# A change to a kernel

A Trainium2 kernel in raw Bass. Each change is traced through the code before it is run; then its result is given, and at the end why.

## The inputs

From the reference program:

~~~python
D_MODEL = 1024
BATCH = 1
SEQ = 512
DEPTH = 2
N_META = 16
ROPE_THETA = 500000.0
EPS = 1e-6
Q_BLOCK = 128
CHUNK = 128
NEG = -1e30
MLA_HEADS = 8
MLA_NOPE = 64
MLA_ROPE = 32
MLA_QK = MLA_NOPE + MLA_ROPE
MLA_V = 64
MLA_Q_RANK = 384
MLA_KV_RANK = 256
SSD_HEADS = 8
SSD_HEAD_DIM = 64
SSD_INNER = SSD_HEADS * SSD_HEAD_DIM
SSD_GROUPS = 2
SSD_STATE = 64
SSD_CONV = 5
SSD_CONV_CH = SSD_INNER + 2 * SSD_GROUPS * SSD_STATE
DIFF_HEADS = 4
DIFF_QK = 64
DIFF_V = 2 * DIFF_QK
DIFF_ROPE = DIFF_QK // 4
MLSTM_HEADS = 4
MLSTM_QK = 64
MLSTM_V = 128
D_MIX = MLA_HEADS * MLA_V + SSD_INNER + DIFF_HEADS * DIFF_V + MLSTM_HEADS * MLSTM_V
D_FF = -(-8 * D_MODEL // (3 * 256)) * 256
IN_COLS = sum(IN_SPLITS)
kernel_name = 'hybrid_mla_ssd_diff_mlstm_encoder'
~~~

The reference program's inputs, by name, type and shape:

~~~text
x: float32 [1, 512, 1024]
meta_tokens: float32 [16, 1024]
attn_norm_g: float32 [2, 1024]
w_in: float32 [2, 1024, 5056]
mla_q_norm_g: float32 [2, 384]
mla_kv_norm_g: float32 [2, 256]
mla_w_uq: float32 [2, 384, 768]
mla_w_ukv: float32 [2, 256, 1024]
mla_q_head_g: float32 [2, 96]
mla_k_head_g: float32 [2, 96]
mla_out_g: float32 [2, 512]
ssd_conv_w: float32 [2, 5, 768]
ssd_conv_b: float32 [2, 768]
ssd_dt_bias: float32 [2, 2, 8]
ssd_a_log: float32 [2, 2, 8]
ssd_d: float32 [2, 8]
ssd_norm_g: float32 [2, 512]
diff_q_head_g: float32 [2, 64]
diff_k_head_g: float32 [2, 64]
diff_lambda: float32 [2, 4, 64]
diff_out_g: float32 [2, 128]
mlstm_i_bias: float32 [2, 2, 4]
mlstm_f_bias: float32 [2, 2, 4]
mlstm_out_g: float32 [2, 128]
w_out: float32 [2, 2048, 1024]
ffn_norm_g: float32 [2, 1024]
w_ffn_in: float32 [2, 1024, 5632]
w_ffn_out: float32 [2, 2816, 1024]
~~~

## The kernel

This version passes the check below. Parts that the changes do not touch are left out, as marked.

~~~python
from contextlib import ExitStack
import numpy as np
import concourse.bass as bass
from concourse import mybir
FP32 = mybir.dt.float32
FP32R = mybir.dt.float32r
BF16 = mybir.dt.bfloat16
ALU = mybir.AluOpType
ACT = mybir.ActivationFunctionType
AX = mybir.AxisListType
DEPTH, D_MODEL, N_META, SEQ = 2, 1024, 16, 512
EPS, NEG = 1e-6, -1e30
P = 128
T = N_META + SEQ
HALF = T // 2
KD = D_MODEL // P
TILES = [(i * P, min(P, T - i * P)) for i in range(-(-T // P))]
NT = len(TILES)
WIDE = NT * P
MLA_H, MLA_NOPE, MLA_ROPE, MLA_V = 8, 64, 32, 64
MLA_QK = MLA_NOPE + MLA_ROPE
MLA_ROWS = MLA_NOPE + 48
Q_RANK, KV_RANK = 384, 256
SSD_H, SSD_P, SSD_G, SSD_N, TAPS = 8, 64, 2, 64, 5
DIFF_H, DIFF_QK, DIFF_V, DIFF_ROPE = 4, 64, 128, 16
ML_H, ML_QK, ML_V = 4, 64, 128
D_FF = 2816
KF = D_FF // P
KM = 16
XS, BM, CM, MISC, ZT, MO, DQ, DK, MQ, MK, MV, CQ, CKV, DV = 0, 4, 5, 6, 7, 11, 15, 19, 23, 25, 27, 31, 34, 36
N_IN = 40
G_TWO, G_SSD, G_ML = 7, 15, 27
TILE_AT = [*range(0, DQ), *range(MQ, CQ), *range(DQ, MQ), *range(CQ, N_IN)]
POS = {t: s for s, t in enumerate(TILE_AT)}
SLOT = KD * P
# ... lines 36 to 38 left out
N_SLOT = S_FOUT + 3 * KD
# ... lines 40 to 46 left out
PIECES = 4
TILE_ORDER = (2, 1, 3, 0, 4)
N_STATE = NT - 1
NDEC = 2 * SSD_H + 2 * ML_H
C_ML, C_DT, C_NM = 2 * SSD_H, NDEC, NDEC + 2 * SSD_H
NCOL = C_NM + 2 * ML_H
NVC = NDEC + NCOL
V_COL, C_COL, M_COL = 0, NDEC, NDEC + C_NM
Q_ROWS, K_SSD, K_ML = 32, 10, 20
# ... lines 56 to 60 left out
    at, out = 0, {}
# ... lines 62 to 68 left out
PARAM, N_PARAM = layout([("attn_g", KD), ("ffn_g", KD), ("q_g", 3), ("kv_g", 2), ("qh_g", 1), ("kh_g", 1), ("mla_out_g", 4),
# ... lines 70 to 77 left out
N_TURN = N_ATT_M + DIFF_U
NORMS = (("z", 0, 4), ("d", 0, 1), ("d", 1, 1), ("d", 2, 1), ("d", 3, 1), ("q", 0, 3), ("d", 4, 1), ("d", 5, 1), ("kv", 0, 2),
# ... lines 80 to 96 stand in the diff
    for slot, what, k in jobs:
        out.setdefault(slot, []).append((what, k))
# ... lines 99 to 108 left out
ML_PLAN = plan([(44, "spread", 0), (45, "spread", 1), (52, "state", 0), (53, "spread", 2), (54, "state", 1), (55, "spread", 3), (56, "state", 2),
                (58, "state", 3)]
               + [(54 + 8 * n + at, what, n) for n in range(NT) for at, what in ((0, "weigh"), (3, "forward"), (6, "backward"))]
               + [(slot, "norm", j) for j, slot in enumerate(NORM_AT)]
               + [(slot - 2, "square", (j, 0)) for j, slot in enumerate(NORM_AT) if NORMS[j][2] == 1]
# ... lines 114 to 119 stand in the diff
TR_X, TR_MV, TR_OM, TR_DV = range(0, 4 * NT, NT)
class Signal:
    def __init__(self, sem, per):
        self.sem, self.per = sem, per
    def at(self, layer, k):
        return layer * self.per + k
def trunk(nc, x_t, w_stream, w_heads, params, consts, out):
    ctx = ExitStack()
    with ctx:
        def sb(name, shape, dtype=FP32):
            return ctx.enter_context(nc.sbuf_tensor(name, shape, dtype))
        def overlaid(name, shape, dtype, at):
            return nc.alloc_sbuf_tensor_at(name, shape, dtype, offset=at)
        def signal(name, per):
            return Signal(ctx.enter_context(nc.semaphore(name)), per)
        h = sb("h", [P, KD, T])
        proj_at = nc.sbuf_base
        proj = sb("proj", [P, N_IN * T])
# ... lines 138 to 144 left out
        w_head = overlaid("w_head", [P, 4, SLOT], FP32, parts_at)
# ... lines 146 to 150 left out
        sq = sb("sq", [P, 2, T])
        rstd = sb("rstd", [P, T])
        rstd2 = sb("rstd2", [P, T])
        ebuf = sb("ebuf", [P, 2, T])
        mbuf = sb("mbuf", [P, 2, WIDE])
        qh = sb("qh", [P, 2, WIDE])
# ... lines 157 to 167 left out
        par = sb("par", [P, DEPTH, N_PARAM])
        sums = sb("sums", [P, 4])
        negmax = sb("negmax", [P, 2])
        rowmax = sb("rowmax", [P, 2])
        rsum = sb("rsum", [P, 2])
        ea = sb("ea", [P, 1])
        lam_p = sb("lam_p", [P, 2, DIFF_QK])
        lam_s = sb("lam_s", [P, 2])
# ... lines 176 to 181 stand in the diff
        hs = sb("hs", [P, 4 * NT])
        pb = ctx.enter_context(nc.psum_tensor("pb", [P, 8, 512], FP32))
        def C(name, rows_=slice(0, P)):
            return con[rows_, CONST[name][0]:CONST[name][1]]
        def par_at(layer, name, i=0, n=1, rows_=slice(0, P)):
            a = PARAM[name][0] + i
            return par[rows_, layer, a:a + n]
        def tile_of(buf, k, a=0, b=T, rows_=slice(0, P)):
            return buf[rows_, k * T + a:k * T + b]
        def halves(ap):
            return ap.rearrange("p (a b) -> p a b", b=HALF)
        def pair(p, rows_=slice(0, P)):
            return pb[rows_, 2 * p:2 * p + 2, 0:HALF]
# ... lines 195 to 237 left out
        MIXED = [ZT + f for f in range(4)] + [MO + f for f in range(4)] + [CQ + f for f in range(4)] + [DV + f for f in range(4)]
# ... lines 239 to 247 left out
        def k_head(hd):
            return (kh[:, 0, :], kh[:, 1, :], tile_of(proj, CM))[hd % 3]
        def q_tiles(layer):
            return TILES if layer < DEPTH - 1 else [(N_META + i * P, P) for i in range(SEQ // P)]
        def n_q(layer):
            return len(q_tiles(layer))
# ... lines 254 to 261 left out
        def query_sums(layer, rows_=slice(0, P)):
# ... lines 263 to 283 left out
        def out_mla(hd):
            own, _ = head_rows(hd)
# ... lines 286 to 288 left out
        def dense_part(layer, u):
            if u < n_q(layer):
                return 0, value_part(u) if layer < DEPTH - 1 else ((0, 2), (2, 4), (4, 6), (6, 8))[u]
            hp, at = (u - 2) // n_q(layer), (u - 2) % n_q(layer)
# ... lines 293 to 297 left out
        def out_part(layer, i):
# ... lines 299 to 316 stand in the diff
                    value(k)
        def prepare(prep, layer, n):
            hd, i = n // n_q(layer), n % n_q(layer)
# ... lines 320 to 326 stand in the diff
                return 2 + (g + 1) % 2
            if G_SSD <= g < G_ML:
# ... lines 329 to 346 left out
        par_in = signal("par_in", 0)
# ... lines 348 to 350 left out
        head_in = [signal(f"head_in{s}", 1) for s in range(4)]
        lead_ready = signal("lead_ready", N_SLOT)
        split = signal("split", N_SLOT)
        mixed_lead = signal("mixed_lead", KM - 1)
        mixed = signal("mixed", KM)
# ... lines 356 to 364 left out
        sq_ready = signal("sq_ready", N_SQ)
        sq_used = signal("sq_used", N_SQ)
        rs_ready = signal("rs_ready", N_RS)
        log_ready = signal("log_ready", N_RS)
        rs_used = signal("rs_used", US_OD + DIFF_H)
# ... lines 370 to 378 left out
        rows_ready = signal("rows_ready", 1)
# ... lines 380 to 415 left out
        c_ps = signal("c_ps", N_STATE)
# ... lines 417 to 424 left out
        nd_scaled = signal("nd_scaled", 2 * NT)
# ... lines 426 to 432 stand in the diff
        osq = signal("osq", NT)
# ... lines 434 to 436 left out
        v_ps = signal("v_ps", NT)
# ... lines 438 to 445 stand in the diff
        r_ready = signal("r_ready", N_ATT_M + DIFF_U)
# ... lines 447 to 464 left out
        def _(sp):
            sp.dma_start(raw[:, 0, :], w_stream[0, :, :]).then_inc(loaded[0].sem, 16)
            sp.dma_start(par[:, 0, 0:KD], params[:, 0, 0:KD]).then_inc(gain_in.sem, 16)
            for k in range(KD):
                sp.dma_start(h[:, k, :], x_t[:, k, :]).then_inc(x_in[k].sem, 16)
# ... lines 470 to 475 stand in the diff
                l, s = r // N_RAW, r % N_RAW
                return (v_ps.sem, v_ps.at(l, NT)) if s == N_IN else (split.sem, split.at(l, s + 1 if s < N_IN else s))
# ... lines 478 to 480 left out
            for n in range(DEPTH * N_RAW):
                l, s = n // N_RAW, n % N_RAW
                if n < RAW:
                    continue
                sp.wait_ge(*released(n - RAW))
                sp.dma_start(raw[:, n % RAW, :], w_stream[streamed(n), :, :]).then_inc(loaded[n % RAW].sem, 16)
                if s == N_IN:
                    for c in (1, 0, 2, 3):
                        sp.wait_ge(w_used.sem, w_used.at(l, N_IN - 1 if c < 2 else N_IN))
                        sp.dma_start(w_head[:, c, :], w_heads[4 * l + c, :, :]).then_inc(head_in[c].sem, 16)
            for k in range(KD):
                sp.wait_ge(evac.sem, evac.at(DEPTH - 1, G_FOUT + k + 1))
                sp.dma_start(out[:, k, :], h[:, k, N_META:T]).then_inc(stored.sem, 16)
            sp.wait_ge(stored.sem, 16 * KD)
        @block.gpsimd
        def _(pool):
            def clear(s):
                for buf in ((), (), (mbuf[:, :, :], cols[:, :, :]), (), (v_tok[:, :],), (qh[:, :, :],), (o_tok[:, :, :], rows2))[s]:
                    nc.gpsimd.memset(buf, 0.0).then_inc(cleared.sem, 1)
            def rest(l, s):
# ... lines 501 to 503 left out
                nc.gpsimd.tensor_tensor(parts[:, n % PARTS, 1, :], w, parts[:, n % PARTS, 0, :].bitcast(FP32),
                                        ALU.subtract).then_inc(split.sem, 1)
            chained = [0]
            def link(ins):
                chained[0] += 1
# ... lines 509 to 516 stand in the diff
                link(nc.gpsimd.tensor_tensor(rstd[first, :], buf[second, :], C("sin_m", second), ALU.mult))
# ... lines 518 to 523 stand in the diff
                src = mixed_source(k)[:, cut]
                nc.gpsimd.tensor_scalar(lead, src, 1.0, None, ALU.mult).then_inc(mixed_lead.sem, 1)
                pool.wait_ge(mixed_lead.sem, mixed_lead.at(l, k + 1))
                nc.gpsimd.tensor_tensor(other, src, lead.bitcast(FP32), ALU.subtract).then_inc(mixed.sem, 1)
            def tables():
                pool.wait_ge(table_in.sem, 16)
                nc.gpsimd.tensor_copy(near[:, 0, :], C("ident"))
                nc.gpsimd.tensor_copy(near[:, 1, :], con[:, mask_at:mask_at + P])
                nc.gpsimd.tensor_copy(near[:, 2, :], con[:, mask_at + 5 * P:mask_at + 6 * P]).then_inc(near_ready.sem, 1)
            def permutations(l):
# ... lines 534 to 538 left out
                for table, own in ((perm_c, C("lin_rs")), (perm_2, lin2[:, :])):
                    to = by_quadrant(table)
# ... lines 541 to 544 left out
                to = perm_v.rearrange("p j (q r) -> p j q r", r=Q_ROWS)
# ... lines 546 to 549 left out
            def ssd_spread(l, k):
# ... lines 551 to 556 left out
                buf = mbuf if k % 2 else ebuf
# ... lines 558 to 614 left out
            def ml_sum(l, n):
# ... lines 616 to 618 left out
                nc.gpsimd.tensor_tensor(o, o, kh[:, 1, 0:4 * (ML_V + 1)].rearrange("p (h v) -> p h v", v=ML_V + 1)[:, :, 0:ML_V],
                                        ALU.add).then_inc(o_ready.sem, 1)
            def cosines(l, j):
                t = NORMS[j][1]
                pool.wait_ge(swapped.sem, swapped.at(l, t + 1))
                nc.gpsimd.tensor_tensor(tile_of(proj, DQ + t), tile_of(proj, DQ + t), C("cos_d"), ALU.mult).then_inc(qcos.sem, 1)
            def ml_job(l, what, n):
                if what == "spread":
                    ml_spread(l, n)
                elif what == "backward":
# ... lines 629 to 634 stand in the diff
                    if l == 0 and s < 7:
                        clear(s)
                    if l == 0 and s == 3:
                        tables()
                    if s == MISC + 2:
                        permutations(l)
                    if MO + 1 <= s < MO + 5:
                        f = s - MO - 1
                        pool.wait_ge(o_tanh.sem, o_tanh.at(l, f + 1))
                        nc.gpsimd.tensor_scalar(tile_of(proj, MO + f), tile_of(proj, MO + f), 0.5, 0.5,
                                                ALU.mult, ALU.add).then_inc(o_sig.sem, 1)
# ... lines 646 to 653 left out
                pool.wait_ge(roped.sem, roped.at(l, 8))
                link(nc.gpsimd.memset(rstd[64:96, :], 0.0))
                link(nc.gpsimd.memset(v_parts[:, NT - 1, :].bitcast(FP32), 0.0))
# ... lines 657 to 675 stand in the diff
                        pool.wait_ge(rs_used.sem, rs_used.at(l, US_OA + 1))
                        for k in range(KD, KD + 4):
                            mixed_split(l, k)
                    if S_OUT1 + 4 <= s < S_OUT2 - 1:
                        f = s - S_OUT1 - 4
                        pool.wait_ge(rs_used.sem, rs_used.at(l, US_OD + f + 1))
                        mixed_split(l, KD + 4 + f)
        @block.tensor
        def _(pe):
            def product(p, lhs_t, rhs, start, stop, rows_=slice(0, P)):
                for a in range(2):
                    last = nc.tensor.matmul(pb[rows_, 2 * p + a, 0:HALF], lhs_t, rhs[:, a * HALF:(a + 1) * HALF],
                                            start=start, stop=stop)
                return last
            def norm_sum(l, s0, n, p, rows_=slice(0, P), ones="ones"):
                for k in range(n):
                    pe.wait_ge(sq_ready.sem, sq_ready.at(l, s0 + k + 1))
                    product(p, C(ones, rows_), sq[rows_, (s0 + k) % 2, :], k == 0, k == n - 1).then_inc(sq_used.sem, 1)
            def added_norm_sum(l, s0, n, p):
                pe.wait_ge(sq_used.sem, sq_used.at(l, s0 + n - 1))
                product(p, C("ones"), sq[:, (s0 + n - 1) % 2, :], True, True).then_inc(sq_used.sem, 1)
            def residual_sum(l, count):
                pe.wait_ge(added.sem, added.at(l, count * KD))
                product(0, C("ones"), rstd2, True, True).then_inc(res_sum.sem, 1)
# ... lines 700 to 971 left out
            for l in range(DEPTH):
# ... lines 973 to 1011 left out
                pe.wait_ge(rs_used.sem, rs_used.at(l, 11))
                def v_product(i):
# ... lines 1014 to 1016 left out
                    for c in range(2):
# ... lines 1018 to 1031 stand in the diff
                        pe.wait_ge(head_in[1 + hd // UQ_HEADS].sem, 16 * (l + 1))
                    if stage in (0, 1):
                        w = w_head[:, 1 + hd // UQ_HEADS, :]
                        o = (hd % UQ_HEADS) * 3 * MLA_ROWS
                        for c in ((0,), (1, 2))[stage]:
                            last = product(p, w[:, o + c * MLA_ROWS:o + (c + 1) * MLA_ROWS], tile_of(proj, CQ + c), c == 0, c == 2, rws)
                        if stage == 1:
# ... lines 1039 to 1057 stand in the diff
                    pe.wait_ge(p_ready.sem, p_ready.at(l, n_att_m(l) + 2 * u))
                    a, w = q_tiles(l)[i]
                    for b in range(2):
                        for m in range(2):
                            r = slice(64 * m, 64 * m + 64)
                            last = nc.tensor.matmul(pb[0:w, 2 * m + b, 0:HALF], tile_of(proj, DQ + hp, a, a + w, r),
                                                    tile_of(proj, DK + hp, b * HALF, (b + 1) * HALF, r), start=True, stop=True)
                            if b == 1:
                                last.then_inc(s_ps.sem, 1)
# ... lines 1067 to 1080 left out
                def attend(m):
                    pe.wait_ge(pt_rest.sem, pt_rest.at(l, (m + 1) * n_ev(l)))
                    for j in range(NT):
                        lead, rest = tile_of(proj_r, PT_LEAD + j), tile_of(proj_r, PT_REST + j)
                        if m < MLA_H:
                            both = v_parts[:, j, m * P:(m + 1) * P]
# ... lines 1087 to 1094 left out
                def mlstm_turned(i):
                    pe.wait_ge(oscaled.sem, oscaled.at(l, i + 1))
# ... lines 1097 to 1103 stand in the diff
                for n in range(n_att_m(l)):
                    hd, i = n // n_q(l), n % n_q(l)
# ... lines 1106 to 1112 stand in the diff
                    turn(n)
                    prepare(prep, l, n)
                    if hd + 2 >= MLA_H and out_part(l, i):
                        g = hd + 2 - MLA_H
                        pe.wait_ge(mixed.sem, mixed.at(l, KD))
# ... lines 1118 to 1172 left out
        def _(act):
            chained = [0]
            def link(ins):
                chained[0] += 1
                ins.then_inc(act_chain.sem, 1)
                act.wait_ge(act_chain.sem, chained[0])
            def square(l, s, src, rows_=slice(0, P)):
                act.wait_ge(sq_used.sem, sq_used.at(l, max(s - 1, 0)))
                dst = sq[rows_, s % 2, :]
# ... lines 1182 to 1206 left out
            def rsqrt(l, s, p, n, dst, rows_=slice(0, P)):
                root_log(l, s, p, n, dst, rows_)
                root_exp(dst, rows_)
# ... lines 1210 to 1221 left out
            def softmax(l, n):
# ... lines 1223 to 1230 left out
                to = ebuf if n < n_att_m(l) else maps_of(u)
# ... lines 1232 to 1236 left out
            def scaled_second(l, u):
                act.wait_ge(r_ready.sem, r_ready.at(l, n_att_m(l) + u + 1))
                second = maps_of(u)[:, 1, :]
# ... lines 1240 to 1249 left out
            def half_out(l, hd):
                own, across = head_rows(hd)
                act.wait_ge(o_ps.sem, o_ps.at(l, hd + 1))
                nc.scalar.activation(queried(l, out_mla(hd)), query_sums(l, across), ACT.Copy).then_inc(o_half.sem, 1)
# ... lines 1254 to 1256 left out
            def out_dif(l, hp):
                act.wait_ge(o_ps.sem, o_ps.at(l, MLA_H + hp + 1))
                nc.scalar.activation(queried(l, tile_of(proj, DV + hp)), query_sums(l), ACT.Copy).then_inc(o_evac.sem, 1)
                act.wait_ge(o_evac.sem, o_evac.at(l, MLA_H + hp + 1))
                square(l, SQ_O + hp, queried(l, tile_of(proj, DV + hp)))
            def log_dif(l, hp):
                act.wait_ge(rs_used.sem, rs_used.at(l, US_OD + hp))
                root_log(l, SQ_O + hp + 1, 3, DIFF_V, rstd2)
            def lead(l, s):
                l, s = l + s // N_SLOT, s % N_SLOT
                if l == DEPTH:
                    return
                n, r = l * N_SLOT + s, l * N_RAW + s + (s >= N_IN)
                act.wait_ge(loaded[r % RAW].sem, 16 * (r // RAW + 1))
# ... lines 1271 to 1277 stand in the diff
                act.wait_ge(tr_ready.sem, tr_ready.at(l, TR_X + i + 1))
# ... lines 1279 to 1281 left out
                nc.scalar.activation(x_tok[0:w, i, :], pb[0:w, turn_bank(TR_X + i), 0:512], ACT.Copy).then_inc(tr_evac.sem, 1)
            def b_token_major(l):
# ... lines 1284 to 1286 left out
                nc.scalar.activation(b_tok[0:w, NT - 1, :], pb[0:w, 3, 0:P], ACT.Copy).then_inc(b_ready.sem, 1)
# ... lines 1288 to 1356 left out
            def norm(l, j):
                what, _, n = NORMS[j]
                act.wait_ge(rs_used.sem, rs_used.at(l, j))
                rsqrt(l, SQ_OF[j] + n, 2, {"z": 512, "d": DIFF_QK, "q": Q_RANK, "kv": KV_RANK}[what], rstd2)
            def ml_job(l, what, n):
# ... lines 1362 to 1370 left out
                elif what == "out":
# ... lines 1372 to 1377 stand in the diff
            lead(0, 0)
            act.wait_ge(gain_in.sem, 16)
            act.wait_ge(eps_ready.sem, 1)
            for l in range(DEPTH):
# ... lines 1382 to 1434 left out
                for p in range(PIECES * (N_IN - G_SSD)):
                    if p % PIECES == 0 and G_SSD + p // PIECES + 1 < N_IN:
                        lead(l, G_SSD + p // PIECES + 1)
                    for what, n in SSD_PLAN.get(p, ()):
                        ssd_job(l, what, n)
# ... lines 1440 to 1456 stand in the diff
                    act.wait_ge(tails_zero.sem, tails_zero.at(l, 1))
                    dst = v_parts[0:w, i, :].rearrange("p (h b v) -> p h b v", h=MLA_H, b=2)[:, :, 0, :]
                    nc.scalar.activation(dst, pb[0:w, VALUE_BANK[i], 0:512].rearrange("p (h v) -> p h v", h=MLA_H),
# ... lines 1460 to 1466 stand in the diff
                    hd, i = n // n_q(l), n % n_q(l)
# ... lines 1468 to 1491 left out
                for i in range(NT):
                    w = TILES[i][1]
                    act.wait_ge(tr_ready.sem, tr_ready.at(l, TR_DV + i + 1))
                    dst = v_parts[0:w, i, :].rearrange("p (h b v) -> p h b v", h=DIFF_H, b=2)[:, :, 0, :]
# ... lines 1496 to 1537 left out
                    lead(l, S_FIN + 2 * j + 3)
                if l + 1 < DEPTH:
# ... lines 1540 to 1546 stand in the diff
                    lead(l, s)
                    k = s - S_FOUT - 4
                    if k >= 0 and k % 3 == 0 and l + 1 < DEPTH:
# ... lines 1550 to 1552 left out
        def _(dve):
            chained = [0]
            def link(ins):
                chained[0] += 1
                ins.then_inc(dve_chain.sem, 1)
                dve.wait_ge(dve_chain.sem, chained[0])
# ... lines 1559 to 1577 left out
            def mixed_split(l, k):
                cut = slice(N_META if l == DEPTH - 1 else 0, T)
                lead, rest = (ap[:, cut] for ap in mixed_parts(k))
                src = tile_of(proj, MIXED[k])[:, cut]
                link(nc.vector.tensor_copy(lead, src))
                nc.vector.tensor_tensor(rest, src, lead.bitcast(FP32), ALU.subtract).then_inc(mixed.sem, 1)
# ... lines 1584 to 1599 left out
            def conv(l, f):
                mid = TAPS // 2
                acc, src = tap_sums(f), tile_of(proj, f)
# ... lines 1603 to 1613 left out
            def normed(l, src, gain, rows_=slice(0, P), count=True):
                ins = nc.vector.scalar_tensor_tensor(out=src, in0=src, scalar=gain, in1=rstd2[rows_, :], op0=ALU.mult, op1=ALU.mult)
                return ins.then_inc(rs_used.sem, 1) if count else ins
# ... lines 1617 to 1834 left out
            def norm(l, j):
                what, t, n = NORMS[j]
                tile = {"z": ZT, "d": DQ, "q": CQ, "kv": CKV}[what] + t
                gain = {"z": "ssd_g", "d": "dq_g" if t < 4 else "dk_g", "q": "q_g", "kv": "kv_g"}[what]
# ... lines 1839 to 1845 left out
            def turned(l, j):
# ... lines 1847 to 1879 left out
            for l in range(DEPTH):
# ... lines 1881 to 1883 left out
                        add_square(l, 0, KD - 1)
# ... lines 1885 to 1891 stand in the diff
                    scale_out(l, g, tile_of(proj, g))
# ... lines 1893 to 1895 left out
                    if g == MISC:
                        dve.wait_ge(table_in.sem, 16)
                        dve.wait_ge(evac.sem, evac.at(l, MISC + 1))
                        nc.vector.tensor_scalar(ebuf[d24, 0, :], tile_of(proj, MISC, rows_=d24), par_at(l, "bias", rows_=d24),
                                                C("sign", d24), ALU.add, ALU.mult).then_inc(dec_u.sem, 1)
# ... lines 1901 to 1907 left out
                    if g == MISC + 2:
# ... lines 1909 to 1912 left out
                        dec, sp, ig = kh[d24, 0, :], mbuf[d24, 1, 0:T], rows2[d24, :]
# ... lines 1914 to 1950 left out
                def value_rest(i):
                    w = TILES[i][1]
                    dve.wait_ge(v_lead.sem, v_lead.at(l, VALUES.index(i) + 1))
# ... lines 1954 to 1975 stand in the diff
                                                              op0=ALU.mult, op1=ALU.mult)
# ... lines 1977 to 1983 stand in the diff
                for n in range(n_att_m(l)):
                    hd, i = n // n_q(l), n % n_q(l)
# ... lines 1986 to 2067 left out
    cq, ckv, kr, z = 0, 384, 640, 672
# ... lines 2069 to 2093 left out
        for hd in range(MLA_H):
# ... lines 2095 to 2109 left out
    def put(name, v, rows_=P):
# ... lines 2111 to 2169 left out
    sel, rs, ig, sp = (np.zeros((P, n), f) for n in (NDEC, NCOL, NCOL, NCOL))
    for r in range(NDEC):
        back = r // SSD_H if r < C_ML else (r - C_ML) // ML_H
# ... lines 2173 to 2201 left out
    got = np.asarray(r.results[0]["out_t"])
    return np.ascontiguousarray(got.transpose(2, 1, 0).reshape(1, SEQ, D_MODEL))
~~~

## The check

Each version is built for the chip and then run in the instruction-level simulator with its race detector on. The run must end, and the outputs must be finite and agree with the reference within bounds. A version can fail by a data race, a semaphore race, a deadlock, NaN or inf, wrong values, a read of memory that it has not written, or a refusal by the build. The simulator fills memory that was never written with NaN and refuses most reads of bytes that still belong to an earlier tile. The race detector takes semaphore waits and drains, with what follows from them, as order. Queue order serves between TensorE's matmuls and transposes, except in the row-tile case below; on another engine it does not order a compute instruction's write after an earlier compute instruction's read, whatever the distance. It also counts as data races, when nothing orders them, two engines on one PSUM bank and 32-partition quadrant, reads included; two matmuls from different row tiles of one tiling mode into one bank and quadrant; and two Pool instructions in which different Q7 cores both read or both write the same 16 partitions, the cores being counted from each operand's start partition. A wait on an engine's compute instruction covers its earlier compute instructions. Most reads of SBUF or PSUM bytes last written under another tensor's name are refused, padding included.

## Change 1, to the kernel above

~~~diff
--- before.py
+++ after.py
@@ -80,17 +80,19 @@
          ("d", 6, 1), ("d", 7, 1))
 SQ_OF = [sum(n for _, _, n in NORMS[:j]) for j in range(len(NORMS))]
 SQ_M = sum(n for _, _, n in NORMS)
-SQ_A = SQ_M + 2 * MLA_H
+N_PREP = MLA_H + MLA_H // 2
+SQ_A = SQ_M + N_PREP
 SQ_O = SQ_A + 4
 N_SQ = SQ_O + DIFF_H
 RS_A, RS_N, RS_M = 0, 1, 12
-RS_OA = RS_M + 2 * MLA_H
+RS_OA = RS_M + N_PREP
 RS_OD = RS_OA + 1
 RS_F = RS_OD + DIFF_H
 N_RS = RS_F + 1
-US_OA = 11 + 2 * MLA_H
+US_OA = 11 + N_PREP
 US_OD = US_OA + 1
-PREPS = [(0, 0), (0, 1), (1, 0), (1, 1)] + [(hd, side) for hd in range(2, MLA_H) for side in (1, 0)]
+PREPS = [(0, 0), (0, 1), (1, 0)] + [e for m in range(1, MLA_H // 2) for e in ((m, 1), (2 * m, 0), (2 * m + 1, 0))]
+KK, RSTD_K, ROPE_SUM = MQ, MQ + 1, MK
 PT_LEAD, PT_REST = 0, 26
 def plan(jobs):
     out = {}
@@ -114,6 +116,7 @@
                + [(slot, "square", (j, c)) for j, c, slot in ((0, 0, 53), (0, 1, 53), (0, 2, 54), (0, 3, 55), (5, 0, 75), (5, 1, 75), (5, 2, 76),
                                                               (8, 0, 85), (8, 1, 85))]
                + [(slot, "add", (j, c)) for j, c, slot in ((0, 1, 54), (0, 2, 55), (0, 3, 57), (5, 1, 75), (5, 2, 77), (8, 1, 86))]
+               + [(57, "rope_square", 0)] + [(61 + n, "rope", n) for n in range(5)]
                + [(slot, "out", n) for n, slot in enumerate(OUT_AT)]
                + [(95, "root", 0), (96, "scale", 0), (96, "scale", 1), (97, "scale", 2), (97, "scale", 3), (98, "root", 1), (99, "scale", 4)]
                + [(slot, "turned", j) for j, slot in TURNED_AT] + [(slot + 1, "roped", j) for j, slot in TURNED_AT])
@@ -176,6 +179,7 @@
         lam_e = sb("lam_e", [P, 2])
         neg_lam = sb("neg_lam", [P, 1])
         gain_d = sb("gain_d", [P, 1])
+        gain_k = sb("gain_k", [P, DEPTH, 2])
         eps = sb("eps", [P, 1])
         den = sb("den", [P, NT])
         den2 = sb("den2", [P, NT])
@@ -299,18 +303,20 @@
             if layer == DEPTH - 1:
                 return (None, (0, 3), (3, 6), (6, 8))[i]
             return (None, (0, 2), (2, 4), (4, 6), (6, 8))[i]
-        OPENING = (("p", 0, 0), ("p", 1, 0), ("t", 0, 0), ("p", 3, 0), ("t", 1, 0), ("p", 2, 0), ("v", 3, 0), ("t", 2, 0), ("p", 4, 0),
-                   ("p", 0, 1), ("p", 1, 1), ("t", 3, 0), ("t", 4, 0), ("v", 4, 0), ("p", 2, 1), ("p", 3, 1), ("v", 0, 0), ("v", 1, 0),
-                   ("p", 4, 1), ("v", 2, 0))
+        OPENING = (("r", 0, 0), ("p", 0, 0), ("p", 1, 0), ("t", 0, 0), ("p", 3, 0), ("t", 1, 0), ("p", 2, 0), ("v", 3, 0), ("t", 2, 0),
+                   ("p", 4, 0), ("p", 0, 1), ("p", 1, 1), ("t", 3, 0), ("t", 4, 0), ("v", 4, 0), ("p", 2, 1), ("v", 0, 0), ("v", 1, 0),
+                   ("v", 2, 0))
         VALUES = [k for what, k, _ in OPENING if what == "v"]
         VALUE_BANK = {3: 4, 4: 4, 0: 5, 1: 4, 2: 5}
         OUT_BANK = (4, 5, 5, 4, 5)
-        def prep_pair(hd, side):
-            return ((0, 1), (3, 1))[hd][side] if hd < 2 else 3
-        def opening(value, turned_out, prep):
-            for what, k, hd in OPENING:
+        def prep_pair(n, side):
+            return side if n == 0 else 3
+        def opening(value, turned_out, prep, rope_sum):
+            for what, k, n in OPENING:
                 if what == "p":
-                    prep(k, hd)
+                    prep(k, n)
+                elif what == "r":
+                    rope_sum()
                 elif what == "t":
                     turned_out(k)
                 else:
@@ -320,7 +326,10 @@
             if hd + 2 < MLA_H:
                 stages = ((), (3,), (4,), (0, 1), (2,)) if layer < DEPTH - 1 else ((3,), (4,), (0, 1), (2,))
                 for stage in stages[i]:
-                    prep(stage, hd + 2)
+                    if stage < 3:
+                        prep(stage, hd + 2)
+                    elif hd % 2 == 0:
+                        prep(stage, hd // 2 + 1)
         TURN, TAIL = 4, 5
         def bank_pair(g):
             if G_TWO <= g < G_SSD:
@@ -426,7 +435,7 @@
         o_ready = signal("o_ready", NT)
         swapped = signal("swapped", 8)
         signed = signal("signed", 0)
-        roped = signal("roped", 8 + 2 * MLA_H)
+        roped = signal("roped", 8 + N_PREP)
         qcos = signal("qcos", 8)
         tr_ready = signal("tr_ready", 4 * NT)
         tr_evac = signal("tr_evac", 4 * NT)
@@ -438,8 +447,14 @@
         v_lead = signal("v_lead", 2 * NT)
         v_ready = signal("v_ready", NT)
         tails_zero = signal("tails_zero", 1)
-        p_ps = signal("p_ps", 2 * MLA_H)
-        p_copy = signal("p_copy", 2 * MLA_H)
+        p_ps = signal("p_ps", N_PREP)
+        p_copy = signal("p_copy", N_PREP)
+        k_added = signal("k_added", MLA_H // 2)
+        rope_squared = signal("rope_squared", 1)
+        rope_turned = signal("rope_turned", 1)
+        rope_ps = signal("rope_ps", 1)
+        rope_summed = signal("rope_summed", 1)
+        rope_low = signal("rope_low", 1)
         s_ps = signal("s_ps", N_ATT)
         max_ready = signal("max_ready", N_ATT)
         p_ready = signal("p_ready", N_ATT)
@@ -470,6 +485,9 @@
             sp.dma_start(raw[:, 1, :], w_stream[1, :, :]).then_inc(loaded[1].sem, 16)
             sp.dma_start(par[:, 0, KD:N_PARAM], params[:, 0, KD:N_PARAM]).then_inc(par_in.sem, 16)
             sp.dma_start(par[:, 1:DEPTH, :], params[:, 1:DEPTH, :]).then_inc(par_in.sem, 16)
+            for l in range(DEPTH):
+                a = PARAM["kh_g"][0]
+                sp.dma_start(gain_k[MLA_NOPE:2 * MLA_NOPE, l, :], params[0:MLA_NOPE, l, a:a + 2]).then_inc(par_in.sem, 16)
             sp.dma_start(con[:, 0:2 * P], consts[:, 0:2 * P]).then_inc(const_in.sem, 16)
             sp.dma_start(con[:, 2 * P:N_CONST], consts[:, 2 * P:N_CONST]).then_inc(table_in.sem, 16)
             def released(r):
@@ -509,8 +527,8 @@
                 ins.then_inc(pool_chain.sem, 1)
                 pool.wait_ge(pool_chain.sem, chained[0])
             def rotate(l, e):
-                hd, side = PREPS[e]
-                buf, half = k_head(hd) if side else qh[:, hd % 2, 0:T], MLA_ROPE // 2
+                hd, half = PREPS[e][0], MLA_ROPE // 2
+                buf = qh[:, hd % 2, 0:T]
                 first, second, both = slice(64, 64 + half), slice(96, 96 + half), slice(MLA_NOPE, MLA_ROWS)
                 pool.wait_ge(rs_used.sem, rs_used.at(l, 11 + e + 1))
                 link(nc.gpsimd.tensor_tensor(rstd[second, :], buf[first, :], C("sin_m", first), ALU.mult))
@@ -518,6 +536,38 @@
                 link(nc.gpsimd.tensor_tensor(buf[both, :], buf[both, :], C("cos_m", both), ALU.mult))
                 nc.gpsimd.tensor_tensor(buf[both, :], buf[both, :], rstd[both, :], ALU.add).then_inc(roped.sem, 1)
                 pool.wait_ge(roped.sem, roped.at(l, 8 + e + 1))
+            def key_square(l, e):
+                s = SQ_M + e
+                pool.wait_ge(rope_summed.sem, rope_summed.at(l, 1))
+                pool.wait_ge(sq_ready.sem, sq_ready.at(l, s + 1))
+                nc.gpsimd.tensor_tensor(sq[:, s % 2, :], sq[:, s % 2, :], tile_of(proj, ROPE_SUM), ALU.add).then_inc(k_added.sem, 1)
+                pool.wait_ge(k_added.sem, k_added.at(l, PREPS[e][0] + 1))
+            def key_rows(l, e):
+                m, low, both = PREPS[e][0], slice(0, 48), slice(MLA_NOPE, MLA_ROWS)
+                pool.wait_ge(rs_ready.sem, rs_ready.at(l, RS_M + e + 1))
+                pool.wait_ge(rope_low.sem, rope_low.at(l, 1))
+                pool.wait_ge(s_ps.sem, s_ps.at(l, max(2 * m - 1, 0) * n_q(l)))
+                link(nc.gpsimd.tensor_tensor(k_head(2 * m)[both, :], tile_of(proj, MISC, rows_=low), tile_of(proj, RSTD_K, rows_=low), ALU.mult))
+                nc.gpsimd.tensor_tensor(k_head(2 * m + 1)[both, :], tile_of(proj, MISC, rows_=both), tile_of(proj, RSTD_K, rows_=both),
+                                        ALU.mult).then_inc(roped.sem, 1)
+                pool.wait_ge(roped.sem, roped.at(l, 8 + e + 1))
+            def rope_turn(l, n):
+                half = MLA_ROPE // 2
+                first, second, both = slice(64, 64 + half), slice(96, 96 + half), slice(MLA_NOPE, MLA_ROWS)
+                own, turned = proj[:, MISC * T:(MISC + 1) * T], qh[:, 0, 0:T]
+                if n == 0:
+                    pool.wait_ge(rope_squared.sem, rope_squared.at(l, 1))
+                    pool.wait_ge(c_ps.sem, c_ps.at(l, N_STATE))
+                    link(nc.gpsimd.memset(turned[64:96, :], 0.0))
+                    link(nc.gpsimd.tensor_scalar(own[both, :], own[both, :], par_at(l, "kh_g", rows_=both), None, ALU.mult))
+                elif n == 1:
+                    link(nc.gpsimd.tensor_tensor(turned[second, :], own[first, :], C("sin_m", first), ALU.mult))
+                elif n == 2:
+                    link(nc.gpsimd.tensor_tensor(turned[first, :], own[second, :], C("sin_m", second), ALU.mult))
+                elif n == 3:
+                    link(nc.gpsimd.tensor_tensor(own[both, :], own[both, :], C("cos_m", both), ALU.mult))
+                else:
+                    nc.gpsimd.tensor_tensor(own[both, :], own[both, :], turned[both, :], ALU.add).then_inc(rope_turned.sem, 1)
             def mixed_split(l, k):
                 cut = slice(N_META if k >= KD and l == DEPTH - 1 else 0, T)
                 lead, other = (ap[:, cut] for ap in mixed_parts(k))
@@ -629,6 +679,8 @@
                     ml_sum(l, n)
                 elif what == "turned":
                     cosines(l, n)
+                elif what == "rope":
+                    rope_turn(l, n)
             for l in range(DEPTH):
                 for s in range(G_SSD + 1):
                     rest(l, s)
@@ -657,19 +709,23 @@
                 link(nc.gpsimd.memset(tile_of(proj_r, PT_LEAD + NT - 1).bitcast(FP32), 0.0))
                 nc.gpsimd.memset(tile_of(proj_r, PT_REST + NT - 1).bitcast(FP32), 0.0).then_inc(tails_zero.sem, 1)
                 pool.wait_ge(tails_zero.sem, tails_zero.at(l, 1))
-                for e in range(2 * MLA_H):
-                    if e == 2 * MLA_H - 1:
+                for e, (n, side) in enumerate(PREPS):
+                    if side:
+                        key_square(l, e)
+                        key_rows(l, e)
+                        continue
+                    if n == MLA_H - 1:
                         rest(l, S_OUT1)
                         pool.wait_ge(split.sem, split.at(l, S_OUT1 + 1))
                     rotate(l, e)
-                    if e == 1:
+                    if n == 2:
                         pool.wait_ge(w_used.sem, w_used.at(l, N_IN))
                         pool.wait_ge(rs_used.sem, rs_used.at(l, RS_N))
                         pool.wait_ge(tr_evac.sem, tr_evac.at(l, TR_OM + NT))
-                    if e % 2 and 1 <= e // 2 <= KD // 2:
-                        mixed_split(l, e - 3)
-                        mixed_split(l, e - 2)
-                        pool.wait_ge(mixed.sem, mixed.at(l, e - 1))
+                    if n in (2, 4):
+                        for k in range(2 * n - 4, 2 * n):
+                            mixed_split(l, k)
+                        pool.wait_ge(mixed.sem, mixed.at(l, 2 * n))
                 for s in range(S_OUT1 + 1, N_SLOT):
                     rest(l, s)
                     if s == S_OUT1 + 3:
@@ -1018,14 +1074,20 @@
                         last = nc.tensor.matmul(pb[0:wd, VALUE_BANK[i], 0:512], tile_of(proj, CKV + c, a, a + wd),
                                                 w_uv[:, c * 512:(c + 1) * 512], start=(c == 0), stop=(c == 1))
                     last.then_inc(v_ps.sem, 1)
-                def prep(stage, hd):
+                def rope_sum():
+                    pe.wait_ge(rope_squared.sem, rope_squared.at(l, 1))
+                    product(1, C("ones", slice(0, 48)), tile_of(proj, MISC, rows_=slice(0, 48)), True, True).then_inc(rope_ps.sem, 1)
+                def prep(stage, n):
                     side = stage // 3
-                    e = PREPS.index((hd, side))
-                    rws = slice(0, MLA_ROWS)
-                    p = prep_pair(hd, side)
+                    e = PREPS.index((n, side))
+                    hd = 2 * n if side else n
+                    rws = slice(0, P if side else MLA_ROWS)
+                    p = prep_pair(n, side)
                     if stage in (0, 3):
-                        pe.wait_ge(log_ready.sem, log_ready.at(l, RS_M + (e if e > 3 else 2 if e == 3 else 0)))
+                        pe.wait_ge(log_ready.sem, log_ready.at(l, RS_M + (e if e > 2 else 0)))
                         pe.wait_ge(o_evac.sem, o_evac.at(l, max(hd - 2, 0)))
+                        if e == 1:
+                            pe.wait_ge(rope_summed.sem, rope_summed.at(l, 1))
                         if e == 2:
                             pe.wait_ge(evac.sem, evac.at(l, N_IN))
                     if stage == 0:
@@ -1039,19 +1101,23 @@
                             last.then_inc(p_ps.sem, 1)
                     elif stage == 3:
                         pe.wait_ge(head_in[0].sem, 16 * (l + 1))
+                        w = w_head[:, 0, :].rearrange("p (h c n) -> p h c n", c=2, n=MLA_NOPE)
                         for c in range(2):
-                            o = (2 * hd + c) * MLA_NOPE
-                            last = product(p, w_head[:, 0, o:o + MLA_NOPE], tile_of(proj, CKV + c), c == 0, c == 1, slice(0, MLA_NOPE))
+                            last = product(p, w[:, hd:hd + 2, c, :], tile_of(proj, CKV + c), c == 0, c == 1)
                         last.then_inc(p_ps.sem, 1)
                     else:
                         pe.wait_ge(p_copy.sem, p_copy.at(l, e + 1))
-                        norm_sum(l, SQ_M + e, 1, p, rws)
+                        if side:
+                            pe.wait_ge(k_added.sem, k_added.at(l, n + 1))
+                        norm_sum(l, SQ_M + e, 1, p, rws, "ones_h" if side else "ones")
                 def scores(n):
                     hd, i = n // n_q(l), n % n_q(l)
                     a = q_tiles(l)[i][0]
                     pe.wait_ge(p_ready.sem, p_ready.at(l, max(n - 1, 0)))
                     if i == 0:
-                        pe.wait_ge(roped.sem, roped.at(l, 8 + 2 * hd + 2))
+                        e = max(PREPS.index((hd, 0)), PREPS.index((hd // 2, 1)))
+                        pe.wait_ge(roped.sem, roped.at(l, 8 + e + 1))
+                        pe.wait_ge(rs_used.sem, rs_used.at(l, 11 + e + 1))
                     product(n % 2, qh[0:MLA_ROWS, hd % 2, a:a + P], k_head(hd)[0:MLA_ROWS, :], True, True).then_inc(s_ps.sem, 1)
                 def score_pair(u):
                     hp, i = u // n_q(l), u % n_q(l)
@@ -1097,7 +1163,7 @@
                     pe.wait_ge(tr_evac.sem, tr_evac.at(l, TR_OM + max(0, i if i == 2 else i - 1)))
                     pe.wait_ge(v_ready.sem, v_ready.at(l, 1 if i == 3 else 0))
                     out_transposes(l, TR_OM + i, to_features(o_ml), i)
-                opening(v_product, mlstm_turned, prep)
+                opening(v_product, mlstm_turned, prep, rope_sum)
                 pe.wait_ge(v_ready.sem, v_ready.at(l, NT))
                 scores(0)
                 scores(1)
@@ -1106,7 +1172,7 @@
                     if n + 2 < n_att_m(l):
                         scores(n + 2)
                     if i == 0 and hd >= 1:
-                        pe.wait_ge(log_ready.sem, log_ready.at(l, RS_M + min(2 * (hd + 2), 2 * MLA_H)))
+                        pe.wait_ge(log_ready.sem, log_ready.at(l, RS_M + min(hd + 2, MLA_H) + min((hd + 1) // 2 + 1, MLA_H // 2)))
                         if hd == MLA_H - 1:
                             pe.wait_ge(evac.sem, evac.at(l, G_OUT1 + 1))
                         attend(hd - 1)
@@ -1271,7 +1337,7 @@
                 if n >= PARTS:
                     act.wait_ge(w_used.sem, n - PARTS + 1)
                 if s == N_IN:
-                    act.wait_ge(p_ps.sem, p_ps.at(l, 2 * MLA_H))
+                    act.wait_ge(p_ps.sem, p_ps.at(l, N_PREP))
                 nc.scalar.activation(parts[:, n % PARTS, 0, :], raw[:, r % RAW, :], ACT.Copy).then_inc(lead_ready.sem, 1)
             def first_token_major(l, i):
                 w = TILES[i][1]
@@ -1372,6 +1438,10 @@
                     ml_out_square(l, n)
                 elif what == "root":
                     ml_out_root(l, n)
+                elif what == "rope_square":
+                    act.wait_ge(rows_ready.sem, rows_ready.at(l, 1))
+                    nc.scalar.activation(tile_of(proj, MISC, rows_=slice(0, 48)), tile_of(proj, MISC, rows_=slice(MLA_NOPE, MLA_ROWS)),
+                                         ACT.Square).then_inc(rope_squared.sem, 1)
                 elif what == "norm":
                     norm(l, n)
             nc.scalar.preload_act_table_set("natural_log_exp_and_others")
@@ -1440,17 +1510,27 @@
                     for what, n in ML_PLAN.get(p, ()):
                         ml_job(l, what, n)
                 rws = slice(0, MLA_ROWS)
-                def prep(stage, hd):
+                def prep(stage, n):
                     side = stage // 3
-                    e = PREPS.index((hd, side))
+                    e = PREPS.index((n, side))
                     if stage in (1, 3):
                         act.wait_ge(p_copy.sem, p_copy.at(l, e + 1))
                         act.wait_ge(sq_used.sem, sq_used.at(l, SQ_M + e - 1))
-                        nc.scalar.activation(sq[rws, (SQ_M + e) % 2, :], k_head(hd)[rws, :] if side else qh[rws, hd % 2, 0:T],
-                                             ACT.Square).then_inc(sq_ready.sem, 1)
+                        if side:
+                            nc.scalar.activation(sq[:, (SQ_M + e) % 2, :], tile_of(proj, KK), ACT.Square).then_inc(sq_ready.sem, 1)
+                        else:
+                            nc.scalar.activation(sq[rws, (SQ_M + e) % 2, :], qh[rws, n % 2, 0:T], ACT.Square).then_inc(sq_ready.sem, 1)
                     elif stage in (2, 4):
                         act.wait_ge(rs_used.sem, rs_used.at(l, 11 + e))
-                        rsqrt(l, SQ_M + e + 1, prep_pair(hd, side), MLA_QK, rstd2, rws)
+                        if stage == 2:
+                            rsqrt(l, SQ_M + e + 1, prep_pair(n, side), MLA_QK, rstd2, rws)
+                        else:
+                            if n:
+                                act.wait_ge(roped.sem, roped.at(l, 8 + PREPS.index((n - 1, 1)) + 1))
+                            rsqrt(l, SQ_M + e + 1, prep_pair(n, side), MLA_QK, tile_of(proj, RSTD_K))
+                def rope_sum():
+                    act.wait_ge(rope_ps.sem, rope_ps.at(l, 1))
+                    nc.scalar.activation(halves(tile_of(proj, ROPE_SUM)), pair(1), ACT.Copy, scale=1.0 / MLA_NOPE).then_inc(rope_summed.sem, 1)
                 def value_lead(i):
                     w = TILES[i][1]
                     act.wait_ge(v_ps.sem, v_ps.at(l, VALUES.index(i) + 1))
@@ -1460,7 +1540,7 @@
                                          ACT.Copy).then_inc(v_lead.sem, 1)
                 def nothing(i):
                     return None
-                opening(value_lead, nothing, prep)
+                opening(value_lead, nothing, prep, rope_sum)
                 softmax(l, 0)
                 scaled_map(l, 0)
                 for n in range(n_att_m(l)):
@@ -1540,7 +1620,7 @@
                     nc.scalar.preload_act_table_set("natural_log_exp_and_others")
                 for s in range(S_FOUT + 2, N_SLOT + 2):
                     if s == N_SLOT + 1 and l + 1 < DEPTH:
-                        act.wait_ge(par_in.sem, 32)
+                        act.wait_ge(par_in.sem, 64)
                         act.wait_ge(w_used.sem, w_used.at(l, N_SLOT - 1))
                         for k in range(KD):
                             gain_lead(l + 1, k)
@@ -1885,7 +1965,7 @@
                 if l == 0:
                     for k in range(KD):
                         add_square(l, 0, k)
-                dve.wait_ge(par_in.sem, 32)
+                dve.wait_ge(par_in.sem, 64)
                 dve.wait_ge(rs_ready.sem, rs_ready.at(l, RS_A + 1))
                 d24 = slice(0, NDEC)
                 for g in range(G_SSD):
@@ -1954,22 +2034,36 @@
                     parts_of = v_parts[0:w, i, :].rearrange("p (h b v) -> p h b v", h=MLA_H, b=2)
                     nc.vector.tensor_tensor(parts_of[:, :, 1, :], pb[0:w, VALUE_BANK[i], 0:512].rearrange("p (h v) -> p h v", h=MLA_H),
                                             parts_of[:, :, 0, :].bitcast(FP32), ALU.subtract).then_inc(v_ready.sem, 1)
-                rws, kr = slice(0, MLA_ROWS), slice(MLA_NOPE, MLA_ROWS)
-                def prep(stage, hd):
+                rws, nope = slice(0, MLA_ROWS), slice(0, MLA_NOPE)
+                def prep(stage, n):
                     side = stage // 3
-                    e = PREPS.index((hd, side))
-                    buf = k_head(hd) if side else qh[:, hd % 2, 0:T]
-                    if stage in (1, 3):
-                        dve.wait_ge(s_ps.sem, s_ps.at(l, max(hd - 1 - side, 0) * n_q(l)))
+                    e = PREPS.index((n, side))
+                    if stage == 1:
+                        dve.wait_ge(s_ps.sem, s_ps.at(l, max(n - 1, 0) * n_q(l)))
+                        dve.wait_ge(rope_turned.sem, rope_turned.at(l, 1))
                         dve.wait_ge(p_ps.sem, p_ps.at(l, e + 1))
-                        if side == 1:
-                            nc.vector.tensor_copy(buf[kr, :], tile_of(proj, MISC, rows_=kr))
-                        m = slice(0, MLA_ROWS if side == 0 else MLA_NOPE)
-                        nc.vector.tensor_copy(halves(buf[m, :]), pair(prep_pair(hd, side), m)).then_inc(p_copy.sem, 1)
+                        nc.vector.tensor_copy(halves(qh[rws, n % 2, 0:T]), pair(prep_pair(n, side), rws)).then_inc(p_copy.sem, 1)
                         dve.wait_ge(p_copy.sem, p_copy.at(l, e + 1))
-                    elif stage in (2, 4):
+                    elif stage == 3:
+                        dve.wait_ge(p_ps.sem, p_ps.at(l, e + 1))
+                        nc.vector.tensor_copy(halves(tile_of(proj, KK)), pair(prep_pair(n, side))).then_inc(p_copy.sem, 1)
+                        dve.wait_ge(p_copy.sem, p_copy.at(l, e + 1))
+                    elif stage == 2:
                         dve.wait_ge(rs_ready.sem, rs_ready.at(l, RS_M + e + 1))
-                        normed(l, buf[rws, :], par_at(l, ("qh_g", "kh_g")[side], rows_=rws), rws)
+                        normed(l, qh[rws, n % 2, 0:T], par_at(l, "qh_g", rows_=rws), rws)
+                    elif stage == 4:
+                        dve.wait_ge(s_ps.sem, s_ps.at(l, max(2 * n - 1, 0) * n_q(l)))
+                        dve.wait_ge(rs_ready.sem, rs_ready.at(l, RS_M + e + 1))
+                        high = slice(MLA_NOPE, 2 * MLA_NOPE)
+                        for rows_, gain, dst in ((nope, par_at(l, "kh_g", rows_=nope), k_head(2 * n)),
+                                                 (high, gain_k[high, l, 0:1], k_head(2 * n + 1))):
+                            last = nc.vector.scalar_tensor_tensor(out=dst[nope, :], in0=tile_of(proj, KK, rows_=rows_), scalar=gain,
+                                                                  in1=tile_of(proj, RSTD_K, rows_=rows_), op0=ALU.mult, op1=ALU.mult)
+                        last.then_inc(rs_used.sem, 1)
+                def rope_sum():
+                    dve.wait_ge(rope_ps.sem, rope_ps.at(l, 1))
+                    dve.wait_ge(rope_turned.sem, rope_turned.at(l, 1))
+                    nc.vector.tensor_copy(tile_of(proj, MISC, rows_=slice(0, 48)), tile_of(proj, MISC, rows_=slice(MLA_NOPE, MLA_ROWS))).then_inc(rope_low.sem, 1)
                 def mlstm_turned(i):
                     def gate(dst, src):
                         return nc.vector.scalar_tensor_tensor(out=dst, in0=src, scalar=par_at(l, "ml_out_g"), in1=dst,
@@ -1977,7 +2071,7 @@
                     if i == 0:
                         dve.wait_ge(o_sig.sem, o_sig.at(l, 4))
                     from_transposes(l, TR_OM + i, feature_block(proj, MO, i), i, True, gate)
-                opening(value_rest, mlstm_turned, prep)
+                opening(value_rest, mlstm_turned, prep, rope_sum)
                 row_max(l, 0)
                 row_max(l, 1)
                 inverse_sum(l, 0)
~~~

### Trace

1. Hunks in order.
- Constants: `N_PREP` = 12 replaces 16. `PREPS` becomes one entry per query head plus one per key pair. `KK, RSTD_K, ROPE_SUM` = proj tiles 23, 24, 25.
- ML plan: `rope_square` at slot 57, `rope` 0..4 at slots 61..65.
- `gain_k` [P,2,2] is new.
- `OPENING`, `prep_pair`, `opening` and `prepare` are rewritten.
- Signals: `roped`, `p_ps` and `p_copy` are resized; six are added.
- SP: two more `par_in` DMAs.
- Pool: `rotate` serves queries only; `key_square`, `key_rows` and `rope_turn` are added; the prep loop is new.
- PE: `rope_sum`, a paired key product in pair 3 (pair 1 for n=0), new waits in `scores` and the attention loop.
- ACT: `rope_square`, a `RSTD_K` root, the `ROPE_SUM` copy.
- DVE: a paired copy, two key scalings, the `rope_low` copy.

2. Do the preps run in `PREPS` order? The list is (0,0),(0,1),(1,0),(1,1),(2,0),(3,0),(2,1),(4,0),(5,0),(3,1),(6,0),(7,0). The opening issues products for (0,0),(0,1),(1,0). `prepare` at hd=0 gives key 1 then query 2; hd=1 gives query 3; hd=2 gives key 2, query 4; hd=5 gives query 7. Counts for `p_ps`, `p_copy`, `log_ready` and `rs_used` advance 1..12 in that order. At hd=1 the attention wait is RS_M + min(3,8) + min(2,4) = RS_M+5, and preps up to e=4 are done there. At hd=7 it is RS_M+12. Consistent.

3. Square parity: SQ_M = 4+8+3+2 = 17. SQ_A moves from 33 to 29 and N_SQ from 41 to 37, so parities are kept. For a key, ACT fills all 128 rows, Pool adds `ROPE_SUM` and raises `k_added`, and PE waits for `k_added.at(l, n + 1)`. Each half sums 64 rows of k² + S/64, which gives |k|²+S; the copy's `scale=1.0 / MLA_NOPE` supplies the 1/64. The definition of `ones_h` is left out; a block of ones per 64 rows is what the use needs.

4. Key product: `w[:, hd:hd+2, c, :]` starts at (2hd+c)·64 and steps 128 between heads, matching the old `o = (2 * hd + c) * MLA_NOPE`. That is 128 stationary columns and 128 output rows. KK rows 0:64 go to head 2n and rows 64:128 to head 2n+1. In the second scaling in0, in1 and `gain_k[high]` all start at partition 64, so the Trainium skill's warning on Vector inputs in different quadrants is not touched.

5. `gain_k` bytes: rows 64:128 of both layers come from two DMAs, so `par_in` ends at 64. DVE waits for 64 before use. `a:a+2` reads one column past `kh_g`, still inside `params` since `mla_out_g` follows. Only column 0 is used.

6. Tile overlap: PT_LEAD takes 0..4, PT_REST 26..30, `k_head` uses CM = 5, and MISC is 6. Tiles 23..25 miss all of these. The placement of `mixed_parts` is left out.

7. MISC rows 0:48: ACT writes squares after `rows_ready`, PE reads them before `rope_ps`, DVE overwrites them after `rope_ps` and `rope_turned`, and Pool reads them after `rope_low`. Ordered in the printed lines; the producer of `rows_ready` is left out.

8. RSTD_K reuse: ACT for n≥1 waits for `roped` of the previous key prep (Pool's reader) and `rs_used.at(l, 11 + e)` (DVE's reader). Head buffers: DVE and Pool both wait for `s_ps` at (2n-1)·n_q, covering the last scores on heads 2n-3 and 2n-2, whose buffers are reused. PE waits for both `roped` and `rs_used` before `scores`. Closed.

9. PSUM pair 1 for `rope_sum`: the PE has passed `rs_used.at(l, 11)`, but the earlier users of banks 2 and 3 are left out. The copy is ordered through `rope_summed` before e=1 writes the pair.

10. Pool core mapping. The Trainium skill's GPSIMD page says consecutive Pool instructions are no barrier between Q7 cores. The check counts cores from each operand's start partition, and flags two unordered Pool instructions in which different cores both read or both write the same 16 partitions. Which new instructions start at 64? In `rotate`, every operation but the last is linked and the last is followed by `pool.wait_ge(roped.sem, ...)`. `key_square` and `key_rows` also end in waits. After start-0 work the loop has `pool.wait_ge(mixed.sem, mixed.at(l, 2 * n))`: n=2 splits k=0..3 and waits for 4; n=4 splits 4..7 and waits for 8. The `rest(l, S_OUT1)` call is followed by its `split` wait. Those places are closed.

11. The same question for `rope_turn`. For n = 0..3 each operation is a `link`, so what follows is ordered behind it. For n = 4 the line is `nc.gpsimd.tensor_tensor(own[both, :], own[both, :], turned[both, :], ALU.add).then_inc(rope_turned.sem, 1)`, with no Pool wait. `both` is 64:112, so core 0 takes 64..79, core 1 takes 80..95 and core 2 takes 96..111. The job sits at slot 65, inside the ML plan. Later Pool work includes `backward` sums, `cosines` on whole tiles and weight splits `rest`, on full 128-partition operands starting at 0, where cores 4, 5 and 6 own those partitions.

12. Does some wait of the next Pool instruction cover it? The only printed waits on `rope_turned` are DVE's, in opening stage 1 and `rope_sum`, long after slot 65. `pool_chain` counts only linked operations, and n=4 is not one; a chain wait after a later instruction comes too late for that instruction. The next full-width instruction is thus unordered after n=4. Its exact identity is in left-out lines, but `cosines` waits on `swapped` and the weight splits follow ACT's lead copies, neither derived from n=4.

13. The front side has the same doubt: a weight split issued between two rope jobs starts at 0, and n = 1, 2, 3 take no wait before their start-64 operation. Pool's slot loop is left out, so this is only possible.

14. Weighing: numbers, counts and tile reuse hold in the printed lines. The exposed place is the last rope operation, which lacks the Pool wait that every other core-shifted group has. Data values would likely be right, so the race detector should speak first, reporting two Pool instructions whose cores meet the same partitions unordered. Remaining doubt lies in the left-out Pool loop.

Verdict before the run: it fails with a data race (chance of passing: 30 in 100).

### Result

The version was refused by the build.

~~~text
AssertionError: matmul: the stationary operand (lhsT) lowers to [[4096, 128], [128, 2], [1, 64]], which must be a [K, M] pattern with exactly one free dimension (got 3 dims including the partition dim); slice or rearrange lhsT so its free dims merge (the compiler back end: "RHS AP can only have one free dimension")
  line 1166, in _: opening(v_product, mlstm_turned, prep, rope_sum)
  line 317, in opening: prep(k, n)
  line 1106, in prep: last = product(p, w[:, hd:hd + 2, c, :], tile_of(proj, CKV + c), c == 0, c == 1)
  line 743, in product: last = nc.tensor.matmul(pb[rows_, 2 * p + a, 0:HALF], lhs_t, rhs[:, a * HALF:(a + 1) * HALF],
~~~

## Trying a fix

The message refuses the stationary operand `w[:, hd:hd + 2, c, :]`, lowered to `[[4096, 128], [128, 2], [1, 64]]`. After the partition dimension come two heads with a step of 128, then 64 adjacent elements. The other rank block of each head lies between them, so 128 is not 64 and the two dimensions cannot merge; `matmul` allows the stationary operand one free dimension. The change's rearranged `w` and the paired `product` in stage 3 set it off. A repair has to give each matmul one contiguous run of 64 columns and still fill rows 0:64 and 64:128 of the pair. Two products per `c` do that, at `(2 * (hd + b) + c) * MLA_NOPE` for `b` = 0 and 1. Repacking `w_heads` would rest on left-out host lines. No other printed `lhsT` takes two free dimensions.

~~~diff
--- before.py
+++ after.py
@@ -1102,7 +1102,9 @@
                     elif stage == 3:
                         pe.wait_ge(head_in[0].sem, 16 * (l + 1))
-                        w = w_head[:, 0, :].rearrange("p (h c n) -> p h c n", c=2, n=MLA_NOPE)
                         for c in range(2):
-                            last = product(p, w[:, hd:hd + 2, c, :], tile_of(proj, CKV + c), c == 0, c == 1)
+                            for b in range(2):
+                                o = (2 * (hd + b) + c) * MLA_NOPE
+                                last = product(p, w_head[:, 0, o:o + MLA_NOPE], tile_of(proj, CKV + c), c == 0, c == 1,
+                                               slice(b * MLA_NOPE, (b + 1) * MLA_NOPE))
                         last.then_inc(p_ps.sem, 1)
                     else:
~~~

Each stationary operand is now 128 partitions by 64 adjacent columns, as before the change. The two accumulation groups in a bank use different quadrants, so neither `start` clears the other, and both use all 128 rows, so no row tiles differ. `p_ps` still rises once per key pair, after the last product. The refusal hid the whole run: the unwaited Pool operations of `rope_turn`, starting at partition 64, may still race with full-width Pool work, which weighs heavily. Chance of passing: 42 in 100.

The patched version failed with a data race.

~~~text
RaceCondition: Serialization hazard (Pool instruction with Q7 core 4 writing SBUF partitions 64-79 then Pool instruction with Q7 core 0 writing SBUF partitions 64-79): the earlier instruction is Pool instruction #102 and engine Pool is only synchronized with Pool instructions through #99 when the current instruction issues; two Q7 cores both reading, or both writing, the same 16 SBUF partitions at the same time can corrupt data and hang the Pool engine (seen on trn2 hardware). Make the Pool engine wait for the earlier instruction's completion before it issues the current one.
Earlier instruction:
I-780 :  PL TensorTensor wait:S[nd_scaled]>=2 out=[dt.float32@o_tok_set+1024:[[2560, 128], [1, 512]]] in=[dt.float32@o_tok_set+1024:[[2560, 128], [1, 512]], dt.float32@kh_set+528:[[1056, 128], [129, 4], [1, 128]]] op=AluOpType.add  update:S[o_ready]++1
Current instruction:
[cut]
~~~

### A second try, on top of the first

The split product cured the refusal; a race that it hid now shows. Earlier Pool instruction #102 is the add of `ml_sum`, output start 0, so core 4 writes partitions 64-79. The Pool engine is synchronized only through #99. The current instruction is cut, but core 0 writing 64-79 means an operand starting at 64: likely the `turned[64:96, :]` memset of `rope_turn` at slot 61, which waits for `rope_squared` and `c_ps`, neither raised by Pool. Change 1 placed it in the plan. Jobs n = 3 and 4 have the same open front, and n = 4 an open back, found in steps 11 to 13. This repair orders each job after all earlier Pool work. A linked start-0 memset on the unused rows 0:64 of `gain_k` does so without left-out counts; a `rope_turned` wait closes the back.

~~~diff
--- before.py
+++ after.py
@@ -556,4 +556,5 @@
                 first, second, both = slice(64, 64 + half), slice(96, 96 + half), slice(MLA_NOPE, MLA_ROWS)
                 own, turned = proj[:, MISC * T:(MISC + 1) * T], qh[:, 0, 0:T]
+                link(nc.gpsimd.memset(gain_k[0:MLA_NOPE, :, :], 0.0))
                 if n == 0:
                     pool.wait_ge(rope_squared.sem, rope_squared.at(l, 1))
@@ -569,4 +570,5 @@
                 else:
                     nc.gpsimd.tensor_tensor(own[both, :], own[both, :], turned[both, :], ALU.add).then_inc(rope_turned.sem, 1)
+                    pool.wait_ge(rope_turned.sem, rope_turned.at(l, 1))
             def mixed_split(l, k):
                 cut = slice(N_META if k >= KD and l == DEPTH - 1 else 0, T)
~~~

The memset starts at partition 0 like the full-width work before it, and the wait in `link` covers that work too, so every start-64 operation issues after it. The DMAs fill only rows 64:128 of `gain_k` and nothing reads the others, so no bytes are contested. Both waits are on Pool's own earlier instructions and cannot deadlock. Left-out users of `qh`, of `MISC` rows 0:48 and of PSUM pair 1 may still hide a race. Chance of passing: 57 in 100.

The patched version passed the check.

The run confirms that the split product with `gain_k` as a barrier, plus the `rope_turned` wait, passes; the patched version was not run on a chip. It cures both faults. No run isolates the back wait or the barriers of n = 1 to 4. Naming the `turned` memset guesses at left-out lines. Steps 11 to 13 do not name every front: step 13 says "n = 1, 2, 3". The first try's "has to" is too strict: weights repacked so that two heads' columns are adjacent would also give one free dimension. Given up: the two-head product and Pool overlap around the rope jobs.

## Why change 1 failed

The assertion fires at the first stage 3 product of `OPENING`, while the kernel is being built. The earlier kernel was protected by taking one head at a time, a contiguous slice of `MLA_NOPE` columns.

The second fault has its own rule. Pool counts its Q7 cores from each operand's start partition, and the Trainium skill's GPSIMD page says that consecutive Pool instructions are no barrier between those cores. So where a changed start lets different cores both read or both write the same 16 partitions, Pool must first wait for the earlier of the two instructions. Waits on the PE or ACT do not supply that unless their increments follow from that work. `link` waits after its instruction, so it protects what follows and not what came before. `rotate` was protected by the Pool waits in front of it; the change put start-64 jobs into the ML plan, where the instruction before them need not be waited for.

On a chip. The build refuses this version, so no program exists and nothing reaches a chip.

The trace in hindsight. Step 4 went wrong. It worked out that `w[:, hd:hd+2, c, :]` "starts at (2hd+c)·64 and steps 128 between heads" and concluded "128 stationary columns", checking which weights are read but never whether the operand is legal. The printed rearrange and slice give the two free dimensions that the message refuses.

Step 14 expected the race detector to speak first, which was wrong: the build stopped first. With the refusal cured, a Pool core race did appear, with a full-width add as the earlier instruction and a start-64 operation as the later one. That is the front side, which step 13 called only possible and sought behind a weight split; the add of `ml_sum` was the one reported. Step 14 was also wrong to call the last rope operation the exposed place: the first rope job, n = 0, has in front of it only waits on `rope_squared` and `c_ps`, which need not cover the Pool work just before it. The back side after n = 4, on which steps 11, 12 and 14 rested the forecast, was reported by no run; the patched version closes it as well.

To carry over. When a change merges two matmuls by widening the stationary slice, write out its [step, count] pairs and check that the free dims merge into one before tracing any ordering. Then, for each new Pool operation that starts at another partition, look for a wait in front of it as well as behind it.
